# A change to a kernel

A Trainium2 kernel in raw Bass. Each change is traced through the code before it is run; then its result is given, and at the end why.

## The inputs

From the reference program:

~~~python
D_MODEL = 2048
BATCH = 1
SEQ = 256
DEPTH = 1
D_CONV = D_MODEL // 2
CONV_GROUPS = 16
CONV_WIDTH = 3
D_ATTN = D_MODEL - D_CONV
N_HEADS = 8
HEAD_DIM = D_ATTN // N_HEADS
D_MIX = D_CONV + D_ATTN
D_IN = 4 * D_CONV + 4 * D_ATTN
MOBA_BLOCK = 256
MOBA_TOPK = 3
Q_CHUNK = 64
EPS = 1e-6
CONV_WIDTH_2 = D_MODEL // 2
CONV_KERNEL = 31
SSM_WIDTH = D_MODEL // 2
SSM_GROUP = 16
SSM_GROUPS = SSM_WIDTH // SSM_GROUP
SSM_STATE = 64
N_BRANCHES = 2
IN_WIDTH = 2 * CONV_WIDTH_2 + SSM_WIDTH + N_BRANCHES * D_MODEL
PEER_HEADS = 8
PEER_KEYS = 128
PEER_EXPERTS = PEER_KEYS * PEER_KEYS
PEER_QDIM = 256
PEER_HALF = PEER_QDIM // 2
PEER_TOPK = 16
PEER_TOKEN_BLOCK = 128
RMS_EPS = 1e-6
LN_EPS = 1e-5
DT_MIN = 1e-3
DT_MAX = 1e-1
_drawn_inputs = setup_inputs
def setup_inputs(seed=0):
    out = dict(first_inputs(seed))
    for name, value in second_inputs(seed + 1).items():
        if name != "x":
            out[name + "_2"] = value
    return out
def setup_inputs(seed=0):
    import zlib
    import numpy as np
    out = dict(_drawn_inputs(seed))
    spreads = {}
    factors = {'norm_mix_2': 3.772,
     'b_gate_2': 26.162,
     'conv_b_dw_2': 13.373,
     'conv_ln_g_2': 13.105,
     'conv_ln_b_2': 24.348,
     'ssm_a_re_2': 64.0,
     'ssm_a_im_2': 19.653,
     'ssm_log_dt_2': 20.602,
     'ssm_b_re_2': 31.662,
     'ssm_b_im_2': 31.44,
     'ssm_c_re_2': 32.6,
     'ssm_c_im_2': 30.749,
     'norm_final_2': 20.167,
     'norm_ffn_2': 13.841}
    for name, (base, spread) in spreads.items():
        noise = np.random.default_rng([zlib.crc32(name.encode()), seed]).standard_normal(out[name].shape)
        drawn = base * np.exp(spread * noise) if base else spread * noise
        out[name] = __import__('jax').numpy.asarray(drawn.astype(out[name].dtype))
    for name, factor in factors.items():
        out[name] = (out[name] * factor).astype(out[name].dtype)
    return out
~~~

## The kernel

This version passes the check below. Parts that the changes do not touch are left out, as marked.

~~~python
from contextlib import ExitStack, contextmanager
import concourse.bass as bass
import concourse.mybir as mybir
F32 = mybir.dt.float32
F32R = mybir.dt.float32r
I32 = mybir.dt.int32
U32 = mybir.dt.uint32
ALU = mybir.AluOpType
ACT = mybir.ActivationFunctionType
AX_X = mybir.AxisListType.X
P = 128
T = 256
TT = T // P
D = 2048
KD = D // P
HALF = D // 2
KH = HALF // P
HEADS = 8
HEAD_DIM = P
EPS = 1e-6
LN_EPS = 1e-5
GROUPS, STATE, GCH = 64, 64, 16
PAIRS = GROUPS // 2
HPAIRS = PAIRS // 2
CHUNK = 16
CHUNKS = T // CHUNK
TAPS2 = 31
PEER_H, PEER_K, KEYS = 8, 16, 128
HEAD_PARTS = ((0, 1), (1, 4), (4, 8))
SCORE_AFTER = [1, 4, 6, 8, 10, 12, 14, 15]
DOTS_AFTER = [3, 4, 3, 3, 4, 3, 4]
PICKS = PEER_H * PEER_K
EARLY_ROWS, MORE_ROWS = 7, 6
ROWS = EARLY_ROWS + MORE_ROWS
EARLY_PICKS = 4 * EARLY_ROWS
SLAB_WQ = 64 + 16 + 56 + 16 + 8 + 16
UNPACED = 3
def slab_before(s):
    return min(6 + (s - UNPACED) // 2, 15)
def row_of(s):
    if s < EARLY_PICKS:
        return s % EARLY_ROWS
    return (EARLY_ROWS + s - EARLY_PICKS) % ROWS
SEQ = [(0, g) for g in range(EARLY_PICKS)]
for _g in range(TT * PICKS):
    SEQ += [(0, _g + EARLY_PICKS)] * (_g + EARLY_PICKS < TT * PICKS) + [(1, _g)]
AT = {row: s for s, row in enumerate(SEQ)}
ROW = [row_of(s) for s in range(len(SEQ))]
USES = [ROW[:s].count(ROW[s]) for s in range(len(SEQ))]
V_ON_DVE = list(range(TT * PICKS - EARLY_PICKS + 1, TT * PICKS, 2))
V_ON_PE = [g for g in range(TT * PICKS) if g not in V_ON_DVE]
SOFTMAX_PARTS = [(0, 0, 4), (0, 4, 8), (1, 0, 8)]
HEAD_ROWS = [range(PEER_K * n, PEER_K * n + PEER_K) for n in range(TT * PEER_H)]
SLAB = 2048
NSLAB = 4
NHIGH = 2
PSLOTS = 2
SQ = 4
TILE_IN = 0
TILE_OUT = TILE_IN + 64
TILE_IN2 = TILE_OUT + 16
TILE_GATE = TILE_IN2 + 24
TILE_CV = TILE_IN2 + 56
TILE_VG = TILE_CV + 16
TILE_OUT2 = TILE_VG + 32
TILE_WQ = TILE_OUT2 + 16
TILES = TILE_WQ + 16
PLAIN = 2
SPLIT_OUT = 64 - PLAIN
SPLIT_BRANCH = SPLIT_OUT + 16
SPLIT_GATE = SPLIT_BRANCH + 4
SPLIT_VG = SPLIT_GATE + 32
SPLIT_OUT2 = SPLIT_VG + 16
SPLIT_AT = 6
SPLIT_SLABS = [*range(PLAIN, 80), *range(80 + SPLIT_AT, 80 + SPLIT_AT + 4), *range(80 + 24, 80 + 56), *range(80 + 56 + 8, 80 + 56 + 8 + 32)]
SPLIT_TILES = [*range(TILE_IN + PLAIN, TILE_IN2), *range(TILE_IN2 + SPLIT_AT, TILE_IN2 + SPLIT_AT + 4), *range(TILE_GATE, TILE_CV),
               *range(TILE_VG + 1, TILE_OUT2, 2), *range(TILE_OUT2, TILE_WQ)]
O_OUT, O_GATE, O_Z, O_OUT2 = KD, 2 * KD, 3 * KD, 3 * KD + KH
def split_in(t):
    return t - PLAIN
def split_tile(i):
    return SPLIT_TILES[i]
def split_slab(i):
    return SPLIT_SLABS[i]
Q0, K0, V0, ZA0, HC0, CG0, BG0, ZC0 = range(0, 64, 8)
GLU0, SIG0, SSM0, GA0, CONV0, LNSQ0 = 0, 8, 16, 24, 8, 56
def gb(n):
    return 40 + n if n < KH else n - KH
def val(u):
    return (8, 12, 48, 52)[u % 4]
BRANCH = [("glu", 0), ("sig", 0), ("glu", 1), ("sig", 1), *(("ssm", n) for n in range(4)),
          *((kind, n) for n in range(2, 8) for kind in ("glu", "sig")), *(("ssm", n) for n in range(4, 8))]
BRANCH_SLAB = {"glu": 0, "sig": KH, "ssm": 2 * KH}
BRANCH_SLOT = {"glu": GLU0, "sig": SIG0, "ssm": SSM0}
SUBT0 = 16
TOPK0 = 48
C_NORM, C_MIX, C_FFN, C_COUT, C_AOUT, C_CONV, C_QG, C_KG = 0, 16, 32, 48, 56, 64, 88, 89
C_GATE, C_CB, C_LNG, C_LNB, C_SKIP = 128, 160, 168, 176, 184
C_TAP = 256
LN_MEAN, LN_SQUARE, LN_VAR, LN_OUT = 19, 22, 23, 27
SSM_OUT, SSM_IN, SSM_OUT_CV = 1, 5, 13
LOW_LAGS = ((10, 14, 21, 25, 29), (3, 7, 12, 16, 20, 25, 29), (4, 9, 13, 17, 22, 26, 30))
LOW_STEPS = (1, 2, 3, 4, 6, 7, 8, 9, 11, 12, 13, 14, 15)
LAM_AFTER = 14
MAGIC = 12582912.0
class Chain:
    def __init__(self, eng, sem):
        self.eng, self.sem, self.n, self.base = eng, sem, 0, 0
    def step(self, ins):
        ins.then_inc(self.sem, 1)
        self.n += 1
    def wait(self, but=0):
        self.eng.wait_ge(self.sem, self.base + (self.n - but))
    def do(self, ins):
        self.step(ins)
        self.wait()
    @contextmanager
    def loop(self, start, end, steps):
        before = self.n
        with self.eng.Fori(start, end) as i:
            self.base, self.n = i * steps + (before - start * steps), 0
            yield i
            assert self.n == steps, (self.n, steps)
        self.base, self.n = 0, before + (end - start) * steps
def build(nc, d):
    ctx = ExitStack()
    with ctx:
        def sb(name, shape, dt=F32):
            return ctx.enter_context(nc.sbuf_tensor(name, shape, dt))
        def sem(name):
            return ctx.enter_context(nc.semaphore(name))
        with nc.sbuf_tensor("weight_low", [P, NSLAB, SLAB], F32R) as w_low, \
                nc.sbuf_tensor("operand_parts", [P, 2, KD, T], F32R) as o_parts, \
                nc.sbuf_tensor("weight_high", [P, NHIGH, SLAB], F32R) as w_high:
            pass
        w_raw = sb("weight_raw", [P, NSLAB, SLAB])
# ... lines 137 to 146 left out
        ps = ctx.enter_context(nc.psum_tensor("ps", [P, 8, 512], F32))
# ... lines 148 to 152 left out
        x_f = x_t[:, :, :].rearrange("p a b -> p (a b)")
        op_a, op_b = opnd[:, 0], opnd[:, 1]
# ... lines 155 to 158 left out
        def conv_out(t, n=1):
            return slots[:, 56 + t:56 + t + n, :] if t < KH else op_b[:, t:t + n, :]
        def slot(s, n=1):
            if isinstance(s, int):
                return slots_f[:, s * T:(s + n) * T]
            return slots_f[:, bass.ds(s * T, n * T)]
# ... lines 165 to 185 left out
        subt = slots_f[:, SUBT0 * T:(SUBT0 + 8) * T].rearrange("p (a b) -> p a b", a=16)
# ... lines 187 to 203 left out
        ps_p = ps[:, 0:PSLOTS, 0:T]
        ps_w = ps[:, 0:PSLOTS, :].rearrange("p a (c t) -> p a c t", c=2)
        ps_m = ps[:, 2:4, :]
        ps_n, ps_s, ps_pt, ps_o = ps[:, 4, :], ps[:, 5, 0:384], ps[:, 6, 0:384], ps[:, 7, 0:T]
# ... lines 208 to 210 left out
        raw_landed = [sem(f"raw_landed{b}") for b in range(NSLAB)]
        params_in, ssm_in, b_in, c_in, subk_in, gain_in = (sem(n) for n in ("params_in", "ssm_in", "b_in", "c_in", "subk_in", "gain_in"))
# ... lines 213 to 216 left out
        proj_done, proj_freed = sem("proj_done"), sem("proj_freed")
        w_high_ready, w_low_ready = sem("w_high_ready"), sem("w_low_ready")
        o_high_ready, o_low_ready = sem("o_high_ready"), sem("o_low_ready")
        misc_done, misc_freed = sem("misc_done"), sem("misc_freed")
        bu_done, bu_freed, cy_done, skip_ready = sem("bu_done"), sem("bu_freed"), sem("cy_done"), sem("skip_ready")
        squared, sq_summed, acc_summed = sem("squared"), sem("sq_summed"), sem("acc_summed")
        rooted, rstd_ready, h_scaled = sem("rooted"), sem("rstd_ready"), sem("h_scaled")
        dve_step = sem("dve_step")
        bdiag_ready, powers_ready = sem("bdiag_ready"), sem("powers_ready")
        head_squared, head_summed, qk_ready, v_copied, v_turned, v_ready = (
            sem(n) for n in ("head_squared", "head_summed", "qk_ready", "v_copied", "v_turned", "v_ready"))
        scores_done, nmax_ready, exp_ready, probs_ready, probs_turned, pt_ready, out_done, out_ready = (
            sem(n) for n in ("scores_done", "nmax_ready", "exp_ready", "probs_ready", "probs_turned", "pt_ready",
                             "out_done", "out_ready"))
        half_read, zc_silu = sem("half_read"), sem("zc_silu")
        za_silu, yconv_raw, y_final = sem("za_silu"), sem("yconv_raw"), sem("y_final")
        scanned, z_ready, conv_done, centred, ln_scaled, conv_act = (
            sem(n) for n in ("scanned", "z_ready", "conv_done", "centred", "ln_scaled", "conv_act"))
        val_gated, merged = sem("val_gated"), sem("merged")
        picks_ready, best_ready, best_exp, dots_ready, gelu_ready, w_ready, diag_ready = (
            sem(n) for n in ("picks_ready", "best_ready", "best_exp", "dots_ready", "gelu_ready", "w_ready", "diag_ready"))
        zero_ready = sem("zero_ready")
        gathered = [sem(f"gathered{n}") for n in range(ROWS)]
        row_free = [sem(f"row_free{n}") for n in range(ROWS)]
        v_summed, v_read, y_ready, out_squared, out_rooted, normed, stored = (
            sem(n) for n in ("v_summed", "v_read", "y_ready", "out_squared", "out_rooted", "normed", "stored"))
        def freed(n):
            return n + PSLOTS
        M_B = 0
        M_TOK, M_S = list(range(M_B + 4, M_B + 12)), []
        def tokens_after(n):
            return (8, 9) if n == 1 else (10, 11) if n == 2 else (12, 13) if n == 3 else (14, 15) if n == 5 else ()
        for n in range(16):
            for u in tokens_after(n):
                M_TOK.append(M_B + 4 + len(M_TOK) + len(M_S))
            if n in SCORE_AFTER:
                M_S.append(M_B + 4 + len(M_TOK) + len(M_S))
        block = ctx.enter_context(nc.Block())
        @block.sync
        def _(sp):
            for g in range(4):
                sp.dma_start(x_t[:, 4 * g:4 * g + 4, :], d["x"][:, 4 * g:4 * g + 4, :]).then_inc(x_in[g], 16)
            w_in, w_out, w_in2, w_val, w_gate, w_cv, w_out2, w_q = (d[n] for n in (
                "w_in", "w_out", "w_in_2", "ssm_w_val_2", "ssm_w_gate_2", "conv_w_out_2", "w_out_2", "peer_w_q_2"))
            def load(w, slab, last_tile):
                at = len(slab_ends)
                if at >= NSLAB:
                    sp.wait_ge(proj_done, slab_ends[at - NSLAB])
                sp.dma_start(w_raw[:, at % NSLAB, :], w[slab]).then_inc(raw_landed[at % NSLAB], 16)
                slab_ends.append(last_tile)
            slab_ends = []
# ... lines 268 to 290 left out
            sp.wait_ge(merged, KD)
            sp.dma_start(subt, d["peer_sub_keys_2"]).then_inc(subk_in, 16)
            for t in range(4, 16):
                load(w_out2, t, TILE_OUT2 + t + 1)
# ... lines 295 to 298 left out
            for t in range(TT):
                for half in range(2):
                    cols = slice(half * HALF, (half + 1) * HALF)
                    sp.wait_ge(normed, 2 * t + half + 1)
                    sp.dma_start(d["out"][0, t * P:(t + 1) * P, cols], y_tok[:, t, cols]).then_inc(stored, 16)
            sp.wait_ge(stored, 16 * 2 * TT)
        @block.gpsimd
        def _(pool):
# ... lines 307 to 318 left out
            nc.gpsimd.iota(iota16, pattern=[[1, 16]], base=0, channel_multiplier=0,
                           allow_small_or_imprecise_dtypes=True).then_inc(zero_ready, 1)
            nc.gpsimd.memset(zero_row, 0.0).then_inc(zero_ready, 1)
            part_of = {first * PEER_K: n + 1 for n, (first, last) in enumerate(HEAD_PARTS)} | {PICKS: len(HEAD_PARTS) + 1}
# ... lines 323 to 339 left out
        def _(pe):
            slabs = []
            def tile(tile0, t, operand, order=None, ready=None):
                kts = operand.shape[1]
                per = SLAB // kts // P
                n = t % per
                if n == 0:
                    pe.wait_ge(raw_landed[len(slabs) % NSLAB], 16 * (len(slabs) // NSLAB + 1))
                    slabs.append(tile0 + t)
                w = w_raw[:, (len(slabs) - 1) % NSLAB, :].rearrange("p (k n) -> p k n", k=kts)[:, :, n * P:(n + 1) * P]
                pe.wait_ge(proj_freed, tile0 + t + 1)
                order = list(range(kts)) if order is None else order
                for k in order:
                    if ready is not None:
                        pe.wait_ge(*ready(k))
                    mm = nc.tensor.matmul(ps_p[:, t % PSLOTS, :], w[:, k, :], operand[:, k, :], start=(k == order[0]),
                                          stop=(k == order[-1]))
                mm.then_inc(proj_done, 1)
# ... lines 358 to 378 left out
            def wide_product(i, order=None, ready=None, place=lambda k: k):
                t = split_tile(i)
                slabs.append(t)
                high = w_high[:, i % NHIGH, :].rearrange("p (k n) -> p k n", k=KD)
                low = w_low[:, split_slab(i) % NSLAB, :].rearrange("p (k n) -> p k n", k=KD)
                out = ps_w[:, t % PSLOTS]
                order = list(range(KD)) if order is None else order
                pe.wait_ge(w_high_ready, i + 1)
                pe.wait_ge(proj_freed, t + 1)
                for k in order:
                    if ready is not None:
                        pe.wait_ge(o_low_ready, ready(k))
                    nc.tensor.matmul(out, high[:, k, :], o_parts[:, :, place(k), :], start=(k == order[0]), stop=False)
                pe.wait_ge(w_low_ready, i + 1)
                for k in order:
                    mm = nc.tensor.matmul(out[:, 1, :], low[:, k, :], o_high[:, place(k), :], start=False, stop=(k == order[-1]))
                mm.then_inc(proj_done, 1)
            def keep_clock(n):
                for _ in range(n):
                    nc.tensor.matmul(ps_s[:, 0:P], ones[:, :], ident[:, :], start=True, stop=True)
            def misc_bank(m, first):
                pe.wait_ge(misc_freed, m if first else m - 1)
                return ps_m[:, m % 2, :]
            def sum_square(n, count, q0, r):
                if n == 0 and r > 1:
                    pe.wait_ge(rooted, r - 1)
                pe.wait_ge(squared, q0 + n + 1)
                nc.tensor.matmul(ps_n[:, 0:T], ones[:, :], sq[:, n % SQ, :], start=(n == 0),
                                 stop=(n == count - 1), skip_group_check=True).then_inc(sq_summed, 1)
            def sum_residual(q0, r):
                keep_clock(7)
                pe.wait_ge(rooted, r - 1)
                pe.wait_ge(sq_summed, q0 + KD)
                nc.tensor.matmul(ps_n[:, 0:T], ones[:, :], sq_acc, start=True, stop=True).then_inc(acc_summed, 1)
                if r == 12:
                    keep_clock(11)
# ... lines 415 to 464 left out
            for t in range(16):
                if t == 0:
                    pe.wait_ge(proj_freed, freed(TILE_OUT))
                wide_product(SPLIT_OUT + t, order=[*range(KH, KD), *range(KH)],
                              ready=(lambda k: KD + (k - KH if k >= KH else k + KH) + 1) if t == 0 else None)
                if 4 <= t < 8:
# ... lines 471 to 474 left out
                    for j in range(4):
                        a = 4 * (u % 2) + j
                        tr = nc.tensor.transpose(bank[:, j * P:(j + 1) * P],
                                                 b_diag[:, u // 2, 4 * a:4 * a + 4, :].rearrange("p r h -> p (r h)"), ident[:, :])
                    tr.then_inc(misc_done, 1)
            sum_residual(32, 12)
            pe.wait_ge(proj_freed, freed(TILE_IN2))
            def ssm_inputs(a):
                pe.wait_ge(proj_freed, freed(TILE_IN2 + BRANCH.index(("ssm", a)) + 1))
                if a == 4:
                    pe.wait_ge(z_ready, 4)
                for c in range(2):
                    for j in range(4):
                        if c == 0 and a > 0:
                            pe.wait_ge(bu_freed, 4 * (a - 1) + j + 1)
                        mm = nc.tensor.matmul(ps_bu[j][:, c * T:(c + 1) * T], bt[32 * j:32 * j + 32, c, a, :],
                                              slot(SSM0 + a)[32 * j:32 * j + 32, :], start=True, stop=True)
                mm.then_inc(bu_done, 1)
            def ssm_outputs(half):
                pe.wait_ge(scanned, half + 1)
                pe.wait_ge(c_signed, 1)
                for n in range(4):
# ... lines 497 to 500 left out
                    for c in range(2):
                        for j in range(4):
                            mm = nc.tensor.matmul(ps_bu[n][32 * j:32 * j + 32, 0:T].rearrange("p (j k) -> p j k", j=CHUNK), ct[:, c, a, 32 * j:32 * j + 32],
                                                  xs[:, :, c, 4 * n + j, :], start=False, stop=(c == 1), skip_group_check=True)
                    mm.then_inc(cy_done, 1)
            pe.wait_ge(misc_freed, M_B + 4)
            first = BRANCH.index(("ssm", 0)) + 1
            for t in range(len(BRANCH)):
# ... lines 509 to 514 left out
            for t in range(32):
# ... lines 516 to 521 left out
                elif t == LN_MEAN:
                    pe.wait_ge(conv_done, 1)
                    pe.wait_ge(rooted, 12)
                    pe.wait_ge(bu_freed, 32)
                    for n in range(KH):
                        mm = nc.tensor.matmul(ps_n[:, 0:T], ones[:, :], slot(CONV0 + n), start=(n == 0), stop=(n == KH - 1))
                    mm.then_inc(centred, 1)
                elif t == LN_VAR:
                    pe.wait_ge(rooted, 13)
                    for n in range(KH):
                        pe.wait_ge(squared, 48 + n + 1)
                        nc.tensor.matmul(ps_n[:, 0:T], ones[:, :], slot(LNSQ0 + n), start=(n == 0),
                                         stop=(n == KH - 1)).then_inc(sq_summed, 1)
            for t in range(16):
                tile(TILE_CV, t, slots[:, CONV0:CONV0 + KH, :], ready=(lambda k: (conv_act, k + 1)) if t == 0 else None)
                if t == SSM_OUT_CV:
                    pe.wait_ge(rooted, 14)
                    ssm_outputs(1)
            for i in range(16):
                for m in range(2):
                    split_product(SPLIT_VG + i, m, KH, ready=(lambda k: O_Z + k + 1) if i == m == 0 else None)
            pe.wait_ge(proj_freed, freed(TILE_OUT2))
            for t in range(16):
                wide_product(SPLIT_OUT2 + t, ready=(lambda k: O_OUT2 + k + 1) if t == 0 else None, place=lambda k: (k + KH) % KD)
            sum_residual(56, 15)
            def head_scores(h):
                pe.wait_ge(proj_freed, freed(TILE_WQ + 2 * h + 2))
                if h == 0:
                    pe.wait_ge(subk_in, 16)
                bank = misc_bank(M_S[h], False)
                for t in range(TT):
                    for c in range(2):
                        mm = nc.tensor.matmul(bank[:, (2 * t + c) * P:(2 * t + c + 1) * P],
                                              slot(2 * h + c)[:, t * P:(t + 1) * P], subt[:, 2 * h + c, :], start=True, stop=True)
                mm.then_inc(misc_done, 1)
            def tokens(u):
                bank = misc_bank(M_TOK[u], u == 0)
                src, t, g = (x_t, op_b)[u // 8], (u // 4) % 2, u % 4
                for j in range(4):
                    tr = nc.tensor.transpose(bank[:, j * P:(j + 1) * P], src[:, 4 * g + j, t * P:(t + 1) * P], ident[:, :])
                tr.then_inc(misc_done, 1)
            pe.wait_ge(proj_freed, freed(TILE_WQ))
            for u in range(8):
                tokens(u)
            for n in range(16):
                tile(TILE_WQ, n, op_b, ready=(lambda k: (h_scaled, 2 * KD + k + 1)) if n == 0 else None)
                for u in tokens_after(n):
                    tokens(u)
                if n in SCORE_AFTER:
                    head_scores(SCORE_AFTER.index(n))
            pe.wait_ge(zero_ready, 2)
            pe.wait_ge(misc_freed, M_S[-1] + 1)
            for t in range(TT):
                if t > 0:
                    pe.wait_ge(v_read, t)
                for c in range(4):
                    nc.tensor.matmul(ps_v[:, c, :], zero_row[:, 0:P], zero_row, start=True, stop=False, skip_group_check=True)
                for n, g in enumerate(V_ON_PE):
                    if g // PICKS != t:
                        continue
                    s = AT[1, g]
# ... lines 583 to 585 left out
                    for c in range(4):
                        mm = nc.tensor.matmul(ps_v[:, c, :], diag[:, n % 16, :], rows[b][:, c * 512:(c + 1) * 512],
                                              start=False, stop=False, skip_group_check=True)
                    mm.then_inc(row_free[b], 1)
                for c in range(4):
                    mm = nc.tensor.matmul(ps_v[:, c, 0:8], zero_row[:, 0:P], zero_row[:, 0:8], start=False, stop=True,
                                          skip_group_check=True)
                mm.then_inc(v_summed, 1)
        @block.scalar
        def _(act):
            def act_copy(dst, src):
                return nc.scalar.activation(dst, src, ACT.Copy)
            act.dma_start(params, d["params"]).then_inc(params_in, 16)
            act.dma_start(ssm_raw, d["ssm_rates"]).then_inc(ssm_in, 16)
            act.wait_ge(eps_ready, 2)
            def split_high(i):
                s = split_slab(i)
                act.wait_ge(raw_landed[s % NSLAB], 16 * (s // NSLAB + 1))
                if i >= NHIGH:
                    act.wait_ge(proj_done, split_tile(i - NHIGH) + 1)
                act_copy(w_high[:, i % NHIGH, :], w_raw[:, s % NSLAB, :]).then_inc(w_high_ready, 1)
            def square(n, q0, src):
                if q0 + n >= SQ:
                    act.wait_ge(sq_summed, q0 if n < SQ else q0 + n - SQ + 1)
                nc.scalar.activation(sq[:, n % SQ, :], src, ACT.Square).then_inc(squared, 1)
            def root(r, q_end, width, eps=eps_c, summed=sq_summed):
                act.wait_ge(summed, q_end)
                if r > 1:
                    act.wait_ge(rstd_ready, r - 1)
                nc.scalar.activation(sdev[:, 0:T], ps_n[:, 0:T], ACT.Sqrt, bias=eps, scale=1.0 / width).then_inc(rooted, 1)
            def half_out(t):
                act.wait_ge(proj_done, TILE_IN + t + 1)
                act_copy(slot(t), ps_w[:, t % PSLOTS, 0, :]).then_inc(half_read, 1)
            def read_out(tile0, n, dst, func=ACT.Copy, **kw):
                act.wait_ge(proj_done, tile0 + (n + 1))
                return nc.scalar.activation(dst, ps_p[:, n % PSLOTS, :], func, **kw).then_inc(proj_freed, 1)
            nc.scalar.activation(small[:, 52:53], eps_c, ACT.Square)
            for n in range(12):
# ... lines 624 to 631 left out
            for k in range(KD):
                act.wait_ge(h_scaled, k + 1)
                act_copy(o_high[:, k, :], normed_in[:, k, :]).then_inc(o_high_ready, 1)
            split_high(split_in(PLAIN + 1))
            for t in range(24):
                if t >= PLAIN:
                    half_out(t)
                    split_high(split_in(t + 2))
            act.wait_ge(proj_freed, freed(24))
            def head_inputs(head):
                act.wait_ge(sq_summed, KD)
                nc.scalar.activation(sq[:, 0, :], slot(head + Q0), ACT.Square).then_inc(head_squared, 1)
                nc.scalar.activation(sq[:, 1, :], slot(head + K0), ACT.Square).then_inc(head_squared, 1)
                act_copy(att_v, slot(head + V0)).then_inc(v_copied, 1)
            def one_head(head):
                act.wait_ge(head_summed, head + 1)
# ... lines 648 to 674 left out
            def conv_gate(t):
                act.wait_ge(proj_freed, freed(56 + t + 1))
                nc.scalar.activation(slot(ZC0 + t), slot(ZC0 + t), ACT.Silu).then_inc(zc_silu, 1)
# ... lines 678 to 711 left out
            def out_squares(tile0, split0, q0, beside=None):
                for n in range(KD):
                    if n == KD - 1:
                        nc.scalar.activation(small[:, 52:53], eps_c, ACT.Sqrt)
                    if n < KD - 2:
                        split_high(split0 + n + 2)
                    act.wait_ge(proj_freed, freed(tile0 + n + 1))
                    square(n, q0, x_t[:, n, :])
                    if beside is not None:
                        beside(n)
            def ssm_matrices(n):
                if 4 <= n < 8:
                    u = n - 4
                    act.wait_ge(misc_done, M_B + u + 1)
                    act_copy(bt[:, u // 2, 4 * (u % 2):4 * (u % 2) + 4, :].rearrange("p a b -> p (a b)"),
                             ps_m[:, u % 2, :]).then_inc(misc_freed, 1)
                elif n == 12:
                    act.wait_ge(c_in, 16)
                    c_im = ct[:, 1].rearrange("p a b -> p (a b)")
                    nc.scalar.activation(c_im, c_im, ACT.Copy, scale=-1.0).then_inc(c_signed, 1)
# ... lines 732 to 736 left out
            def ssm_inputs(a):
                act.wait_ge(bu_done, a + 1)
                for j in range(4):
                    act_copy(xs[:, :, :, (4 * a + j) % HPAIRS, :].rearrange("p j c k -> p c j k"),
                             ps_bu[j].rearrange("p (c k j) -> p c j k", c=2, k=CHUNKS)).then_inc(bu_freed, 1)
            def skip_matrix(a):
                nc.scalar.activation(skip_diag[:, a % 4, :], ident[:, :], ACT.Copy, scale=params[:, C_SKIP + a:C_SKIP + a + 1]).then_inc(skip_ready, 1)
            def ssm_gelu(a):
                act.wait_ge(cy_done, a + 1)
                nc.scalar.activation(slot(SSM0 + a).rearrange("p (k j) -> p k j", j=CHUNK),
                                     ps_bu[a % 4][:, 0:T].rearrange("p (j k) -> p k j", j=CHUNK),
                                     ACT.Gelu_apprx_tanh).then_inc(z_ready, 1)
            def z_high(a):
                act.wait_ge(z_ready, a + 1)
                act_copy(o_high[:, a, :], slot(SSM0 + a)).then_inc(o_high_ready, 1)
            first = BRANCH.index(("ssm", 0)) + 1
            for t, (kind, n) in enumerate(BRANCH):
# ... lines 754 to 766 left out
            for t in range(32):
# ... lines 768 to 776 left out
                elif t == LN_MEAN:
                    act.wait_ge(centred, 1)
                    nc.scalar.activation(sdev[:, 0:T], ps_n[:, 0:T], ACT.Copy, scale=1.0 / HALF).then_inc(rooted, 1)
                elif t == LN_SQUARE:
                    act.wait_ge(centred, 2)
# ... lines 782 to 802 left out
            def merged_high(n):
                act.wait_ge(merged, n + 1)
                act_copy(o_high[:, (n + KH) % KD, :], slot(GA0 + n)).then_inc(o_high_ready, 1)
            for t in range(32):
                u, m = t // 4, t % 4
                if m == 0 and u >= 4:
                    act.wait_ge(val_gated, u - 3)
                read_out(TILE_VG, t, slot(val(u) + m), ACT.Copy if m < 2 else ACT.Sigmoid)
                if t % 2 == 1:
                    split_high(SPLIT_VG + t // 2 + 2)
                if m == 3 and 1 <= u < 5:
                    merged_high(2 * u - 2)
                    merged_high(2 * u - 1)
            act.wait_ge(proj_done, TILE_OUT2)
            for n in range(KH, KD):
                merged_high(n)
            out_squares(TILE_OUT2, SPLIT_OUT2, 56)
            root(15, 2, D, summed=acc_summed)
            def scores_out(h):
                m = M_S[h]
                act.wait_ge(misc_done, m + 1)
                act_copy(x_f.rearrange("p (t a) -> p t a", t=TT)[:, :, 2 * h * KEYS:2 * (h + 1) * KEYS],
                         ps_m[:, m % 2, :].rearrange("p (t a) -> p t a", t=TT)).then_inc(misc_freed, 1)
            def tokens_out(u):
                act.wait_ge(misc_done, M_TOK[u] + 1)
                dst, t, g = (y_tok, h_tok)[u // 8], (u // 4) % 2, u % 4
                act_copy(dst[:, t, 512 * g:512 * g + 512], ps_m[:, M_TOK[u] % 2, :]).then_inc(misc_freed, 1)
            def softmax_exp(part):
                t, first, last = SOFTMAX_PARTS[part]
                cols = slice(t * P + first * PEER_K, t * P + last * PEER_K)
                act.wait_ge(best_ready, part + 1)
                nc.scalar.activation(gates[:, cols], gates[:, cols], ACT.Exp).then_inc(best_exp, 1)
            def head_gelu(head):
                cols = slice(HEAD_ROWS[head][0], HEAD_ROWS[head][-1] + 1)
                act.wait_ge(dots_ready, head + 1)
                nc.scalar.activation(pick_w[:, cols], dots[:, cols], ACT.Gelu_apprx_tanh).then_inc(gelu_ready, 1)
            for u in range(8):
                tokens_out(u)
            for n in range(16):
                read_out(TILE_WQ, n, slot(n))
                for u in tokens_after(n):
                    tokens_out(u)
                if n in SCORE_AFTER:
                    scores_out(SCORE_AFTER.index(n))
                if n == 12:
                    softmax_exp(0)
                elif n == 14:
                    head_gelu(0)
            def out_root(t):
                nc.scalar.activation(small[:, 52:53], eps_c, ACT.Sqrt)
                act.wait_ge(y_ready, t + 1)
                nc.scalar.activation(onehot, y_tok[:, t, :], ACT.Square, accum_out=out_ss[:, t:t + 1]).then_inc(out_squared, 1)
                act.wait_ge(out_squared, t + 1)
                nc.scalar.activation(out_sd[:, t:t + 1], out_ss[:, t:t + 1], ACT.Sqrt, bias=eps_c, scale=1.0 / D).then_inc(out_rooted, 1)
            for head, picked in enumerate(HEAD_ROWS):
# ... lines 858 to 874 left out
        def _(dve):
# ... lines 876 to 878 left out
            v.memset(ln_eps_c, LN_EPS).then_inc(eps_ready, 1)
            v.memset(ps_p, 0.0).then_inc(proj_freed, PSLOTS)
            v.memset(ps_o, 0.0).then_inc(out_ready, 1)
            for m in range(4):
# ... lines 883 to 889 left out
            def sum_out(t):
                if t < PLAIN:
                    dve.wait_ge(proj_done, TILE_IN + t + 1)
                    v.tensor_copy(slot(t), ps_p[:, t % PSLOTS, :]).then_inc(proj_freed, 1)
                else:
                    dve.wait_ge(half_read, t - PLAIN + 1)
                    v.tensor_tensor(slot(t), slot(t), ps_w[:, t % PSLOTS, 1, :], ALU.add).then_inc(proj_freed, 1)
            def input_tile(t):
                sum_out(t - 2)
                split_low(split_in(t))
            def split_low(i):
                s = split_slab(i)
                dve.wait_ge(w_high_ready, i + 1)
                v.tensor_tensor(w_low[:, s % NSLAB, :], w_raw[:, s % NSLAB, :], w_high[:, i % NHIGH, :], ALU.subtract).then_inc(w_low_ready, 1)
            def invert_root(r):
                dve.wait_ge(rooted, r)
                v.reciprocal(rstd[:, 0:T], sdev[:, 0:T]).then_inc(rstd_ready, 1)
                dve.wait_ge(rstd_ready, r)
            def scale_residual(r, c0, operand):
                invert_root(r)
                for k in range(KD):
                    v.scalar_tensor_tensor(out=operand[:, k, :], in0=x_t[:, k, :], scalar=params[:, k + c0:k + c0 + 1],
                                           in1=rstd[:, 0:T], op0=ALU.mult, op1=ALU.mult).then_inc(h_scaled, 1)
            scale_residual(1, C_NORM, normed_in)
            for k in range(KD):
# ... lines 915 to 920 left out
            def scal(out, in0, s1, s2, op0, op1):
                own.do(v.tensor_scalar(out, in0, s1, s2, op0, op1))
            def stt(out, in0, s, in1, op0, op1):
                own.do(v.scalar_tensor_tensor(out=out, in0=in0, scalar=s, in1=in1, op0=op0, op1=op1))
            def tt(out, a, b, op):
                own.do(v.tensor_tensor(out, a, b, op))
            def exp_series(x, n, r, p):
                scal(r, x, -174.0, 176.0, ALU.max, ALU.min)
                scal(n, r, 1.4426950408889634, MAGIC, ALU.mult, ALU.add)
                scal(n, n, -MAGIC, None, ALU.add, ALU.bypass)
                stt(r, n, -0.693359375, r, ALU.mult, ALU.add)
                stt(r, n, 2.12194440e-4, r, ALU.mult, ALU.add)
                scal(p, r, 1.0 / 5040, None, ALU.mult, ALU.bypass)
                for c in (1.0 / 720, 1.0 / 120, 1.0 / 24, 1.0 / 6, 0.5, 1.0):
                    stt(p, p, c, r, ALU.add, ALU.mult)
                scal(p, p, 1.0, None, ALU.add, ALU.bypass)
            def exp_scale(n, r, p, s):
                scal(r, n, 0.5, MAGIC, ALU.mult, ALU.add)
                scal(r, r, -MAGIC, None, ALU.add, ALU.bypass)
                tt(n, n, r, ALU.subtract)
                for half in (r, n):
                    scal(s.bitcast(I32), half, 127.0, 8388608.0, ALU.add, ALU.mult)
                    tt(p, p, s, ALU.mult)
            def exp(x, n, r, p, s):
                exp_series(x, n, r, p)
                exp_scale(n, r, p, s)
# ... lines 947 to 1042 left out
            def conv_tap(tap):
                lag = 2 - tap
                for n in range(KH):
                    w = params[:, C_CONV + tap * KH + n:C_CONV + tap * KH + n + 1]
                    u, y = slot(CG0 + n), slot(HC0 + n)
                    if lag == 0:
                        ins = v.tensor_scalar(y, u, w, None, ALU.mult)
                    else:
                        ins = v.scalar_tensor_tensor(out=y[:, lag:T], in0=u[:, 0:T - lag], scalar=w, in1=y[:, lag:T],
                                                     op0=ALU.mult, op1=ALU.add)
                    own.step(ins)
                own.wait()
# ... lines 1055 to 1092 left out
            def norm_branch(r, s0, c0, tile=None):
                invert_root(r)
                for n in range(KH):
                    if n == 4 and tile is not None:
                        sum_out(tile)
                    own.step(v.scalar_tensor_tensor(out=slot(s0 + n), in0=slot(s0 + n), scalar=params[:, c0 + n:c0 + n + 1],
                                                    in1=rstd[:, 0:T], op0=ALU.mult, op1=ALU.mult))
                own.wait()
# ... lines 1101 to 1107 left out
            def gated(n):
                dve.wait_ge(zc_silu, n + 1)
                v.tensor_tensor(slot(HC0 + n), slot(HC0 + n), slot(ZC0 + n), ALU.mult).then_inc(y_final, 1)
# ... lines 1111 to 1141 left out
            def operand_low(count, src, dst):
                dve.wait_ge(o_high_ready, count)
                v.tensor_tensor(o_low[:, dst, :], src, o_high[:, dst, :], ALU.subtract).then_inc(o_low_ready, 1)
# ... lines 1145 to 1151 left out
                def rotate(here, source, j, width):
                    by_re, by_im = (prod[n][:, 0:2 * HPAIRS * width].rearrange("p (c r k) -> p c r k", c=2, r=HPAIRS) for n in range(2))
                    part = lambda c: source[:, c].unsqueeze(1).broadcast_to([P, 2, HPAIRS, width])
                    power = lambda table: table[:, :, j, pairs].unsqueeze(3).broadcast_to([P, 2, HPAIRS, width])
                    own.wait()
                    own.step(v.tensor_tensor(by_re, part(0), power(powers), ALU.mult))
                    own.step(v.tensor_tensor(by_im, part(1), power(crossed), ALU.mult))
                    own.wait(1)
                    own.step(v.tensor_tensor(here, here, by_re, ALU.add))
                    own.wait()
                    own.step(v.tensor_tensor(here, here, by_im, ALU.add))
# ... lines 1163 to 1193 left out
            def centre():
                dve.wait_ge(rooted, 13)
                acc = slots[:, CONV0:CONV0 + KH, :]
                own.do(v.tensor_tensor(acc, acc, sdev[:, 0:T].unsqueeze(1).broadcast_to([P, KH, T]), ALU.subtract))
                v.tensor_copy(small[:, 46:47], small[:, 0:1]).then_inc(centred, 1)
                v.tensor_copy(small[:, 47:48], small[:, 0:1]).then_inc(rstd_ready, 1)
            def scale_conv():
                dve.wait_ge(rooted, 14)
                v.reciprocal(ln_rstd, sdev[:, 0:T]).then_inc(rstd_ready, 1)
                dve.wait_ge(rstd_ready, 14)
                for n in range(KH):
                    v.scalar_tensor_tensor(out=slot(CONV0 + n), in0=slot(CONV0 + n), scalar=params[:, C_LNG + n:C_LNG + n + 1],
                                           in1=ln_rstd, op0=ALU.mult, op1=ALU.mult).then_inc(ln_scaled, 1)
            def gate_conv(u):
                dve.wait_ge(proj_freed, freed(TILE_CV + 2 * u + 2))
                own.step(v.tensor_tensor(slots[:, GA0 + 2 * u:GA0 + 2 * u + 2, :], slots[:, GA0 + 2 * u:GA0 + 2 * u + 2, :],
                                         conv_out(2 * u, 2), ALU.mult))
            def beside_scan(j):
                if j in LOW_STEPS:
                    split_low(SPLIT_GATE + 19 + LOW_STEPS.index(j))
                elif j == 5:
                    centre()
                elif j == 10:
                    scale_conv()
            def gate_values(u):
                dve.wait_ge(proj_freed, freed(TILE_VG + 4 * u + 4))
                own.do(v.tensor_tensor(slot(val(u), 2), slot(val(u), 2), slot(val(u) + 2, 2), ALU.mult))
                v.tensor_tensor(slot(gb(2 * u), 2), slot(gb(2 * u), 2), slot(val(u), 2), ALU.mult).then_inc(val_gated, 1)
                dve.wait_ge(val_gated, u + 1)
                own.wait()
                v.tensor_tensor(slot(GA0 + 2 * u, 2), slot(GA0 + 2 * u, 2), slot(gb(2 * u), 2), ALU.add).then_inc(merged, 2)
            def merged_low(n):
                operand_low(O_OUT2 + n + 1, slot(GA0 + n), (n + KH) % KD)
# ... lines 1227 to 1258 left out
            s4 = tk_s.rearrange("p (h c k) -> p h c k", h=PEER_H, c=2)
            def best16(src, val, idx):
                n = range(len(src))
                for half in range(2):
                    at = slice(8 * half, 8 * half + 8)
                    for m in n:
                        own.step(v.max(val[m][:, at], src[m]))
                    own.wait()
                    for m in n:
                        own.step(v.max_index(idx[m][:, at], val[m][:, at], src[m]))
                    if half == 0:
                        for m in n:
                            own.step(v.match_replace(src[m], val[m][:, at], src[m], -3.0e38))
                    own.wait()
            def head_picks(t, h):
                dve.wait_ge(misc_freed, M_S[h] + 1)
                own.wait()
                two = range(2)
                best16([key_s[:, t, 2 * h + c, :] for c in two], [tk_s[:, (2 * h + c) * 16:(2 * h + c + 1) * 16] for c in two],
                       [tk_iu[:, (2 * h + c) * 16:(2 * h + c + 1) * 16] for c in two])
                own.do(v.tensor_tensor(tk_cand.rearrange("p (a b) -> p a b", a=16),
                                       s4[:, h, 0, :].unsqueeze(2).broadcast_to([P, 16, 16]),
                                       s4[:, h, 1, :].unsqueeze(1).broadcast_to([P, 16, 16]), ALU.add))
                best16([tk_cand], [tk_best[:, h * 16:(h + 1) * 16]], [tk_pos[:, h * 16:(h + 1) * 16]])
            def experts(t, first, last):
                own.wait()
                dve.wait_ge(zero_ready, 1)
                n, at = (last - first) * PEER_K, slice(first * PEER_K, last * PEER_K)
                keys = slice(first * 2 * PEER_K, last * 2 * PEER_K)
                own.step(v.tensor_scalar(tk_hi[:, at], tk_pos[:, at], 4, None, ALU.logical_shift_right))
                own.step(v.tensor_scalar(tk_lo[:, at], tk_pos[:, at], 15, None, ALU.bitwise_and))
# ... lines 1290 to 1303 left out
            def less_best(part):
                t, first, last = SOFTMAX_PARTS[part]
                g = gates[:, t * P + first * PEER_K:t * P + last * PEER_K].rearrange("p (h k) -> p h k", h=last - first)
                best = tk_best[:, first * PEER_K:last * PEER_K].rearrange("p (h k) -> p h k", h=last - first)
                own.wait()
                v.tensor_tensor(g, best, best[:, :, 0:1].broadcast_to([P, last - first, PEER_K]), ALU.subtract).then_inc(best_ready, 1)
            def softmax(part):
                t, first, last = SOFTMAX_PARTS[part]
                g = gates[:, t * P + first * PEER_K:t * P + last * PEER_K].rearrange("p (h k) -> p h k", h=last - first)
                dve.wait_ge(best_exp, part + 1)
                own.do(v.tensor_reduce(head_sum[:, first:last], g, AX_X, ALU.add))
                own.do(v.reciprocal(head_rs[:, first:last], head_sum[:, first:last]))
                own.do(v.tensor_tensor(g, g, head_rs[:, first:last].unsqueeze(2).broadcast_to([P, last - first, PEER_K]), ALU.mult))
            def dot_row(g):
                s = AT[0, g]
                b = ROW[s]
                dve.wait_ge(gathered[b], 16 * (USES[s] + 1))
                v.scalar_tensor_tensor(out=rows[b], in0=rows[b], scalar=1.0, in1=h_tok[:, g // PICKS, :], op0=ALU.mult,
                                       op1=ALU.mult, accum_out=dots[:, g:g + 1]).then_inc(row_free[b], 1)
            def head_dots(head):
                for s in {ROW[AT[0, g]]: AT[0, g] for g in HEAD_ROWS[head]}.values():
                    dve.wait_ge(row_free[ROW[s]], USES[s] + 1)
                v.tensor_copy(small[:, 48:49], small[:, 0:1]).then_inc(dots_ready, 1)
            def weigh(head):
                dve.wait_ge(gelu_ready, head + 1)
                cols = slice(HEAD_ROWS[head][0], HEAD_ROWS[head][-1] + 1)
                v.tensor_tensor(pick_w[:, cols], pick_w[:, cols], gates[:, cols], ALU.mult).then_inc(w_ready, 1)
            def add_row(g):
                s = AT[1, g]
                b, t = ROW[s], g // PICKS
                dve.wait_ge(gathered[b], 16 * (USES[s] + 1))
                v.scalar_tensor_tensor(out=y_tok[:, t, :], in0=rows[b], scalar=pick_w[:, g:g + 1], in1=y_tok[:, t, :],
                                       op0=ALU.mult, op1=ALU.add).then_inc(row_free[b], 1)
                dve.wait_ge(row_free[b], USES[s] + 1)
            def add_sums(t):
                dve.wait_ge(v_summed, t + 1)
                own.do(v.tensor_tensor(y_tok[:, t, :].rearrange("p (c n) -> p c n", c=4), y_tok[:, t, :].rearrange("p (c n) -> p c n", c=4),
                                       ps_v, ALU.add))
                v.tensor_copy(small[:, 49:50], small[:, 0:1]).then_inc(v_read, 1)
            def sums_ready():
                v.tensor_copy(small[:, 50:51], small[:, 0:1]).then_inc(y_ready, 1)
            def finish(t):
                dve.wait_ge(out_rooted, t + 1)
                own.do(v.reciprocal(out_rs[:, t:t + 1], out_sd[:, t:t + 1]))
                dve.wait_ge(gain_in, 16)
                for half in range(2):
                    cols = slice(half * HALF, (half + 1) * HALF)
                    v.scalar_tensor_tensor(out=y_tok[:, t, cols], in0=y_tok[:, t, cols], scalar=out_rs[:, t:t + 1],
                                           in1=gain_b[:, cols], op0=ALU.mult, op1=ALU.mult).then_inc(normed, 1)
            done = 0
            for h in range(PEER_H):
# ... lines 1355 to 1402 left out
_DIRECT = ["w_in", "w_out", "w_in_2", "conv_w_out_2", "ssm_w_val_2", "ssm_w_gate_2", "w_out_2", "peer_w_q_2", "peer_u_2", "peer_v_2",
           "norm_final_2"]
_IN_SLABS = ("w_in", "w_out", "w_in_2", "conv_w_out_2", "ssm_w_val_2", "ssm_w_gate_2", "w_out_2", "peer_w_q_2")
def in_slabs(w):
    kts = w.shape[0] // P
    n = SLAB // kts
    return w.reshape(kts, P, w.shape[1] // n, n).transpose(2, 1, 0, 3).reshape(-1, P, SLAB)
def by_partition(a):
    return a.reshape(-1, P).T
# ... lines 1412 to 1419 left out
    def states(a):
        return a.reshape(PAIRS, 2 * STATE).T
# ... lines 1422 to 1431 left out
def kernel(**inputs):
# ... lines 1433 to 1439 left out
    for name, a in laid_out.items():
        a = np.ascontiguousarray(a)
        arrays[f"in_{name}"] = a
        aps[name] = nc.dram_tensor(f"in_{name}", a.shape, mybir.dt.from_np(a.dtype), kind="ExternalInput").ap()
    aps["out"] = nc.dram_tensor("out_y", (1, T, D), F32, kind="ExternalOutput").ap()
# ... lines 1445 to 1448 left out
~~~

## The check

Each version is built for the chip and then run in the instruction-level simulator with its race detector on. The run must end, and the outputs must be finite and agree with the reference within bounds. A version can fail by a data race, a semaphore race, a deadlock, NaN or inf, wrong values, a read of memory that it has not written, or a refusal by the build. The simulator fills memory that was never written with NaN and refuses most reads of bytes that still belong to an earlier tile.

## Change 1, to the kernel above

~~~diff
--- before.py
+++ after.py
@@ -233,6 +233,7 @@
         scanned, z_ready, conv_done, centred, ln_scaled, conv_act = (
             sem(n) for n in ("scanned", "z_ready", "conv_done", "centred", "ln_scaled", "conv_act"))
         val_gated, merged = sem("val_gated"), sem("merged")
+        first_done, first_out, first_scored, first_keys = (sem(n) for n in ("first_done", "first_out", "first_scored", "first_keys"))
         picks_ready, best_ready, best_exp, dots_ready, gelu_ready, w_ready, diag_ready = (
             sem(n) for n in ("picks_ready", "best_ready", "best_exp", "dots_ready", "gelu_ready", "w_ready", "diag_ready"))
         zero_ready = sem("zero_ready")
@@ -243,9 +244,9 @@
         def freed(n):
             return n + PSLOTS
         M_B = 0
-        M_TOK, M_S = list(range(M_B + 4, M_B + 12)), []
+        M_TOK, M_S = list(range(M_B + 4, M_B + 16)), []
         def tokens_after(n):
-            return (8, 9) if n == 1 else (10, 11) if n == 2 else (12, 13) if n == 3 else (14, 15) if n == 5 else ()
+            return (12, 13) if n == 3 else (14, 15) if n == 5 else ()
         for n in range(16):
             for u in tokens_after(n):
                 M_TOK.append(M_B + 4 + len(M_TOK) + len(M_S))
@@ -544,16 +545,31 @@
             for t in range(16):
                 wide_product(SPLIT_OUT2 + t, ready=(lambda k: O_OUT2 + k + 1) if t == 0 else None, place=lambda k: (k + KH) % KD)
             sum_residual(56, 15)
+            def score(bank, h, t):
+                for c in range(2):
+                    mm = nc.tensor.matmul(bank[:, (2 * t + c) * P:(2 * t + c + 1) * P],
+                                          slot(2 * h + c)[:, t * P:(t + 1) * P], subt[:, 2 * h + c, :], start=True, stop=True)
+                return mm
             def head_scores(h):
                 pe.wait_ge(proj_freed, freed(TILE_WQ + 2 * h + 2))
-                if h == 0:
-                    pe.wait_ge(subk_in, 16)
                 bank = misc_bank(M_S[h], False)
-                for t in range(TT):
-                    for c in range(2):
-                        mm = nc.tensor.matmul(bank[:, (2 * t + c) * P:(2 * t + c + 1) * P],
-                                              slot(2 * h + c)[:, t * P:(t + 1) * P], subt[:, 2 * h + c, :], start=True, stop=True)
-                mm.then_inc(misc_done, 1)
+                if h > 0:
+                    score(bank, h, 0)
+                score(bank, h, 1).then_inc(misc_done, 1)
+            def first_head(t):
+                cols = slice(t * P, (t + 1) * P)
+                for n in range(2):
+                    at = (SLAB_WQ + n) % NSLAB
+                    if t == 0:
+                        pe.wait_ge(raw_landed[at], 16 * ((SLAB_WQ + n) // NSLAB + 1))
+                        slabs.append(TILE_WQ + n)
+                        pe.wait_ge(proj_freed, TILE_WQ + n + 1)
+                    w = w_raw[:, at, :].rearrange("p (k n) -> p k n", k=KD)
+                    for k in range(KD):
+                        if n == t == 0:
+                            pe.wait_ge(h_scaled, 2 * KD + k + 1)
+                        mm = nc.tensor.matmul(ps_p[:, n % PSLOTS, cols], w[:, k, :], op_b[:, k, cols], start=(k == 0), stop=(k == KD - 1))
+                    mm.then_inc(first_done if t == 0 else proj_done, 1)
             def tokens(u):
                 bank = misc_bank(M_TOK[u], u == 0)
                 src, t, g = (x_t, op_b)[u // 8], (u // 4) % 2, u % 4
@@ -563,8 +579,17 @@
             pe.wait_ge(proj_freed, freed(TILE_WQ))
             for u in range(8):
                 tokens(u)
-            for n in range(16):
-                tile(TILE_WQ, n, op_b, ready=(lambda k: (h_scaled, 2 * KD + k + 1)) if n == 0 else None)
+            first_head(0)
+            for u in range(8, 12):
+                tokens(u)
+            pe.wait_ge(first_out, 2)
+            pe.wait_ge(subk_in, 16)
+            pe.wait_ge(rooted, 15)
+            score(ps_n, 0, 0).then_inc(first_scored, 1)
+            first_head(1)
+            for n in range(1, 16):
+                if n > 1:
+                    tile(TILE_WQ, n, op_b)
                 for u in tokens_after(n):
                     tokens(u)
                 if n in SCORE_AFTER:
@@ -821,8 +846,9 @@
             def scores_out(h):
                 m = M_S[h]
                 act.wait_ge(misc_done, m + 1)
-                act_copy(x_f.rearrange("p (t a) -> p t a", t=TT)[:, :, 2 * h * KEYS:2 * (h + 1) * KEYS],
-                         ps_m[:, m % 2, :].rearrange("p (t a) -> p t a", t=TT)).then_inc(misc_freed, 1)
+                at = slice(1 if h == 0 else 0, TT)
+                act_copy(x_f.rearrange("p (t a) -> p t a", t=TT)[:, at, 2 * h * KEYS:2 * (h + 1) * KEYS],
+                         ps_m[:, m % 2, :].rearrange("p (t a) -> p t a", t=TT)[:, at]).then_inc(misc_freed, 1)
             def tokens_out(u):
                 act.wait_ge(misc_done, M_TOK[u] + 1)
                 dst, t, g = (y_tok, h_tok)[u // 8], (u // 4) % 2, u % 4
@@ -838,8 +864,19 @@
                 nc.scalar.activation(pick_w[:, cols], dots[:, cols], ACT.Gelu_apprx_tanh).then_inc(gelu_ready, 1)
             for u in range(8):
                 tokens_out(u)
+            for n in range(2):
+                act.wait_ge(first_done, n + 1)
+                act_copy(slot(n)[:, 0:P], ps_p[:, n, 0:P]).then_inc(first_out, 1)
+            act.wait_ge(first_scored, 1)
+            act_copy(x_f[:, 0:2 * KEYS], ps_n[:, 0:2 * KEYS]).then_inc(first_keys, 1)
+            for u in range(8, 12):
+                tokens_out(u)
             for n in range(16):
-                read_out(TILE_WQ, n, slot(n))
+                if n < 2:
+                    act.wait_ge(proj_done, TILE_WQ + n + 1)
+                    act_copy(slot(n)[:, P:T], ps_p[:, n, P:T]).then_inc(proj_freed, 1)
+                else:
+                    read_out(TILE_WQ, n, slot(n))
                 for u in tokens_after(n):
                     tokens_out(u)
                 if n in SCORE_AFTER:
@@ -1271,7 +1308,10 @@
                             own.step(v.match_replace(src[m], val[m][:, at], src[m], -3.0e38))
                     own.wait()
             def head_picks(t, h):
-                dve.wait_ge(misc_freed, M_S[h] + 1)
+                if t == h == 0:
+                    dve.wait_ge(first_keys, 1)
+                else:
+                    dve.wait_ge(misc_freed, M_S[h] + 1)
                 own.wait()
                 two = range(2)
                 best16([key_s[:, t, 2 * h + c, :] for c in two], [tk_s[:, (2 * h + c) * 16:(2 * h + c + 1) * 16] for c in two],
~~~

### Trace

1. The hunks in order.
   - Hunk 1 adds semaphores `first_done`, `first_out`, `first_scored`, `first_keys`.
   - Hunk 2 makes `M_TOK` start as 12 entries and drops `tokens_after(1)` and `tokens_after(2)`. It changes the numbering of uses of the two `ps_m` banks.
   - Hunk 3 (PE) adds `score` and `first_head`. `head_scores(0)` keeps only t = 1, and the `subk_in` wait moves.
   - Hunk 4 (PE) gives the order tokens 0..7, `first_head(0)`, tokens 8..11, score into `ps_n`, `first_head(1)`, then the loop from n = 1.
   - Hunk 5 (ACT) makes `scores_out(0)` copy only token block 1.
   - Hunk 6 (ACT) gives the order `tokens_out` 0..7, two copies to `slot(n)[:, 0:P]`, a wait on `first_scored`, a copy of `ps_n` to `x_f`, then `tokens_out` 8..11, with half reads for n < 2.
   - Hunk 7 (DVE) makes `head_picks(0, 0)` wait on `first_keys`.

2. Numbering of the misc uses. `M_TOK = list(range(4, 16))`, so token use u has m = 4 + u for u = 0..11. At n = 1, `M_S[0]` = 4 + 12 + 0 = 16. At n = 3, tokens 12 and 13 get 17 and 18. At n = 4, `M_S[1]` = 4 + 14 + 1 = 19. At n = 5, tokens 14 and 15 get 20 and 21, and n = 6 gives 22. The PE issue order is the same sequence 4..15, 16, 17, 18, 19, 20, 21, 22. The numbering itself is consistent on PE.

3. `first_head(0)`. TILE_WQ = 64 + 16 + 56 + 16 + 32 + 16 = 200, and `SLAB_WQ` = 64 + 16 + 56 + 16 + 8 + 16 = 176, so the slabs sit at `w_raw` places 0 and 1. The wait is `raw_landed[at]` >= 16 * 45, because 176 // 4 + 1 = 45 and 177 // 4 + 1 = 45. The two tiles go to `ps_p` banks 0 and 1, columns 0..127. Are these banks free? `pe.wait_ge(proj_freed, freed(TILE_WQ))` demands 202, which covers both earlier readers. The operand `op_b` is guarded by `h_scaled` 2 * KD + k + 1 at the first tile. `first_done` reaches 2 with nothing needed from ACT beyond what precedes. This part runs.

4. Does the second half damage the first in a bank? `first_head(1)` uses start=True on columns 128..255 of the same bank. The Trainium skill's PSUM page says that the first matmul of a group clears the written bits over the bank, not the data. Columns 0..127 would moreover have been read already, because PE waits `first_out` >= 2 before it. No corruption arises there.

5. How many uses has `misc_freed` counted when PE comes to token 8? `misc_bank` waits on `misc_freed` for `m if first else m - 1`, so use m needs use m - 2 to be evacuated. Uses 0..3 are the four B transposes, each released by `ssm_matrices` with `.then_inc(misc_freed, 1)`, and `pe.wait_ge(misc_freed, M_B + 4)` expects exactly that. Then `tokens_out(0)` to `tokens_out(7)` add 8, for 12. Could an unseen increment make it larger? `head_picks` takes `misc_freed >= M_S[h] + 1` as proof that use `M_S[h]` has been copied, which holds only with one increment per use and no surplus.

6. PE, tokens 8..11, by hand.
   - `tokens(8)`: m = 12, bank 0, needs `misc_freed` >= 11. Satisfied by `tokens_out(6)`.
   - `tokens(9)`: m = 13, bank 1, needs 12. Satisfied by `tokens_out(7)`.
   - `tokens(10)`: m = 14, bank 0, needs 13. This demands the copy of use 12, which is `tokens_out(8)`.
   - `tokens(11)`: m = 15, needs 14, which is `tokens_out(9)`.

7. Where does ACT stand when PE waits for 13? After `tokens_out(7)` it passes `first_done` 1 and 2 and brings `first_out` to 2. Next comes `act.wait_ge(first_scored, 1)`. The copy to `x_f` and then `for u in range(8, 12): tokens_out(u)` come behind it on the same in-order queue. So `misc_freed` stays at 12 until `first_scored` is 1.

8. Who raises `first_scored`? Only `score(ps_n, 0, 0).then_inc(first_scored, 1)` on PE, after the loop `for u in range(8, 12): tokens(u)`. PE stands inside that loop at u = 10. The PE wait is an instruction of its own in the stream, and the partial reorder of that engine pulls only weight loads ahead, not matmuls past a wait. The score matmuls cannot be reached. The cycle is: PE needs `misc_freed` 13 from ACT; ACT needs `first_scored` 1 from PE.

9. Could another engine break it? DVE waits on `misc_freed` in `head_picks`, and the printed DVE code never increments it; gpsimd and sync show no increment of it either. DVE itself would wait at `head_picks(0, 0)` for `first_keys`, which ACT issues after `first_scored`. The left-out lines of DVE cannot hold a surplus increment without spoiling the exact counts of step 5.

10. Does anything fail before that point? `first_out` copies write slots 0 and 1, the same slots that `read_out(TILE_WQ, n, slot(n))` wrote at this phase. ACT reads `ps_p` after `first_done`, and PE writes only `ps_m` meanwhile, in other banks. `tokens(8)` and `tokens(9)` read `op_b`, whose last `h_scaled` count PE has already waited for in `first_head(0)`. No race shows up.

11. Remaining places. `ps_n` is guarded against root 15 by `rooted` >= 15. The keys written to `x_f[:, 0:2 * KEYS]` overlay `x_t`, whose token transposes 0..7 are finished once ACT has read them. Four more semaphores are small against the 256 on the core, of which some are reserved. The half-tile copies for n < 2 raise `proj_freed` once each, the same count as `read_out`. None of these stops the build.

12. Weighing: the wait cycle between `tokens(10)` on PE and `act.wait_ge(first_scored, 1)` depends on no timing and is met on every schedule, since only two banks serve four transposes while the reader is held. The forecast is a hang in the simulator, with PE, ACT and then DVE stopped.

Verdict before the run: it deadlocks (chance of passing: 2 in 100).

### Result

The version deadlocked.

~~~text
DeadlockException: Deadlock detected!
simulate(): machine quiescent with 33 timeline(s) still parked — deadlock:
  core 0 I-12982: parked on SemWait { wait: SyncWait { sync_type: semaphore, id: 172, ant_name: Some("first_scored"), wait_mode: sem_ge_imm, wait_value: Some(1), wait_reg: None }, receive_overhead_ns: 8 }
  core 0 I-16158: parked on SemWait { wait: SyncWait { sync_type: semaphore, id: 173, ant_name: Some("first_keys"), wait_mode: sem_ge_imm, wait_value: Some(1), wait_reg: None }, receive_overhead_ns: 11 }
  core 0 I-418: parked on SemWait { wait: SyncWait { sync_type: semaphore, id: 122, ant_name: Some("proj_done"), wait_mode: sem_ge_imm, wait_value: Some(201), wait_reg: None }, receive_overhead_ns: 0 }
[cut]
~~~

## Trying a fix

Step 8 names the cycle: ACT's `first_scored` wait for 1 precedes `tokens_out(8)`, while PE needs `misc_freed` 13 at `tokens(10)`. DVE's `first_keys` wait and the `proj_done` wait for 201, raised by `first_head(1)`, follow. Matching ACT's order to PE's removes it. The message is cut.

~~~diff
--- before.py
+++ after.py
@@ -868,8 +868,8 @@
                 act.wait_ge(first_done, n + 1)
                 act_copy(slot(n)[:, 0:P], ps_p[:, n, 0:P]).then_inc(first_out, 1)
+            for u in range(8, 12):
+                tokens_out(u)
             act.wait_ge(first_scored, 1)
             act_copy(x_f[:, 0:2 * KEYS], ps_n[:, 0:2 * KEYS]).then_inc(first_keys, 1)
-            for u in range(8, 12):
-                tokens_out(u)
             for n in range(16):
                 if n < 2:
~~~

ACT evacuates uses 12 to 15 before it waits for the score, so PE gets `misc_freed` 13 and 14 and reaches `score(ps_n, 0, 0)`. No count changes, and `first_keys` now also implies that token block 0 is in `h_tok`. The remaining risk is a left-out buffer overlap or wait that relied on `head_picks(0, 0)` starting after `M_S[0]`, which the deadlock would have hidden. The printed waits make that the smaller likelihood. Chance of passing: 84 in 100.

The patched version passed the check.

The run confirms that the cycle is gone and that no second fault showed; the patched version was not run on a chip. It cures the fault without a changed count. Ahead of the `first_scored` wait ACT needs `tokens_out(8)` and `tokens_out(9)`; moving 10 and 11 too puts `first_keys` behind two more copies. No other printed place needs mending.

## Why change 1 failed

The deciding rule is in the code: `misc_bank` waits `misc_freed` for `m - 1`, so use m of the two `ps_m` banks needs use m − 2 copied out. Before the change ACT went from `tokens_out(7)` straight to `read_out(TILE_WQ, 0, slot(0))`, the order in which PE issued that work.

A chip would hang too: the Trainium skill's page on debugging hangs names an unsatisfiable set of semaphore waits as a cause. Not run there.

The trace in hindsight. The forecast was right. Steps 6 to 8 decided it.

Step 10 is false in "PE writes only `ps_m` meanwhile". `first_done` reaches 1 after n = 0, so ACT may copy `ps_p[:, 0, 0:P]` while `first_head(0)` writes `ps_p` bank 1 for n = 1. The banks differ, so no collision follows.

Step 9 rests partly on left-out lines for the absence of a surplus `misc_freed` increment. The patched version passed by moving only `tokens_out(8)` to `tokens_out(11)` ahead of the `first_scored` wait, which bears out that PE was held for want of those copies. The printed part of the message does not show PE's own wait on `misc_freed`; that half of the cycle is read from the code. Step 9's claim that DVE would stop at `first_keys` is borne out by I-16158. The trace named no second fault.

To carry over. When one engine's queue gains a wait between two evacuations of a ring of banks, count how many ring uses the producer issues before the increment that wait needs. Any of those uses whose bank needs an evacuation behind the wait closes a cycle.
